# A change to a kernel

A Trainium2 kernel in Tile. Each change is traced through the code before it is run; then its result is given, and at the end why.

## The inputs

From the reference program:

~~~python
D_MODEL = 1024
BATCH = 1
SEQ = 256
DEPTH = 1
DEC_BATCH = 1
DEC_SEQ = 1024
PAST_LEN = 512
GRID_W = 64
D_RNN = 1024
N_RNN_HEADS = 4
RNN_HEAD_DIM = D_RNN // N_RNN_HEADS
RNN_CONV_W = 4
RNN_CONV_LEFT = 2
RGLRU_C = 8.0
D_HY = 1024
HY_ORDER = 2
HY_CONV_W = 3
HY_CONV_LEFT = 1
HY_EMB_BANDS = 16
HY_EMB_DIM = 1 + 2 * HY_EMB_BANDS
HY_FILTER_HIDDEN = 64
HY_DECAY_TARGET = 1e-2
HY_FAST_DECAY_PCT = 0.3
HY_SLOW_DECAY_PCT = 1.5
HY_MIN_DECAY = math.log(HY_DECAY_TARGET) / HY_SLOW_DECAY_PCT
HY_MAX_DECAY = math.log(HY_DECAY_TARGET) / HY_FAST_DECAY_PCT
D_IN = 2 * D_RNN + 3 * D_HY + 2 * D_MODEL
N_KEYS = 128
N_EXPERTS = N_KEYS * N_KEYS
PEER_HEADS = 8
PEER_KEY_DIM = 256
PEER_HALF = PEER_KEY_DIM // 2
PEER_TOPK = 16
PEER_TOKEN_BLOCK = 128
DN_ALPHA = (2.0 * DEPTH) ** 0.25
DN_BETA = (8.0 * DEPTH) ** -0.25
LN_EPS = 1e-5
kernel_name = "hybrid_rglru_hyena_peer_prefix_step"
~~~

## The kernel

This version passes the check below. Parts that the changes do not touch are left out, as marked.

~~~python
import math
from contextlib import ExitStack
import numpy as np
import concourse.bass as bass
import concourse.tile as tile
from concourse import mybir
from concourse._compat import with_exitstack
from concourse.masks import make_identity
F32 = mybir.dt.float32
F32R = mybir.dt.float32r
I32 = mybir.dt.int32
U32 = mybir.dt.uint32
# ... lines 13 to 16 left out
P = 128
D = 1024
# ... lines 19 to 21 left out
TOPK = 16
ALPHA = 2.0 ** 0.25
EPS = 1e-5
GRID_W = 64
BANDS = 16
PAIRS = [(a, 16 // (a + 1)) for a in range(8)]
# ... lines 28 to 34 stand in the diff
    out = []
    for name, start, stop, each in segments:
        for i in range(start, stop):
            out.append((int(first), (name, i)))
# ... lines 39 to 47 stand in the diff
        self.tt = nt // P
        self.cn = min(nt, 512)
        self.chunks = list(range(0, nt, self.cn))
        self.small = nt <= 2 * P
        self.w = 1 if self.small else 2
        self.cw = 512 // self.w
        self.groups = _time_groups(nt)
        self.route = {}
def _time_groups(L):
    if L == 2 * P:
        return [[(0, 1)], [(L - 1, -1)]]
    Q, H = L // 4, L // 2
    n = [(0, 1), (Q - 1, -1)]
    flip = lambda top: [(top - a, -d) for a, d in n]
    return [n, flip(H - 1), [(H + a, d) for a, d in n], flip(L - 1)]
def _steps(start, d):
    if d > 0:
        return slice(start, start + P)
    e = start - P
    return slice(start, e if e >= 0 else None, -1)
@with_exitstack
def body(ctx, tc, A, O):
    nc = tc.nc
# ... lines 71 to 83 stand in the diff
    nc.gpsimd.iota(iota_k[:], pattern=[[1, NK]], base=0, channel_multiplier=0, allow_small_or_imprecise_dtypes=True)
    def numbers(pool, n, w):
        t = pool.tile([P, n, w], BF, name=f"numbers{n}")
        nc.vector.tensor_copy(t[:], iota_k[:, 0:n, None].to_broadcast([P, n, w]))
        return t
    ALL = slice(None)
    def const(name, shape, dt=F32):
        t = cp.tile(list(shape), dt, name="c_" + name)
        nc.sync.dma_start(t[:], A[name])
        return t
    count = {"bank": 0, "lo": 0}
    def bank(s, banks=None):
        n = count["bank"] = count["bank"] + 1
        banks = banks or s.banks
        return banks[n % len(banks)].tile([P, 512], F32, tag="bank", name=f"bank{n}")
    def mm(out, terms):
        ops = []
        for l, r in terms:
            if len(l) == 1:
                ops.append((l[0], r[0]))
            else:
                ops += [(l[0], r[0]), (l[0], r[1]), (l[1], r[0])]
        for i, (l, r) in enumerate(ops):
            nc.tensor.matmul(out, l, r, start=(i == 0), stop=(i == len(ops) - 1))
# ... lines 108 to 114 left out
    def behind(ins, earlier):
        if earlier is not None:
            tc.add_manual_dep(ins.ins, earlier.ins.name, mybir.DependencyInfo(mybir.DependencyClass.NoSync, mybir.DependencyReason.DATA), reason="order")
        return ins
# ... lines 119 to 126 left out
        at = [m for first, m in pace if first <= i]
        if at:
            tc.add_manual_dep(ins.ins, marks[at[-1]].name, mybir.DependencyInfo(mybir.DependencyClass.NoSync, mybir.DependencyReason.DATA), reason="pace")
    def elt(share):
        count["lo"] += 1
        n = count["lo"]
        return nc.gpsimd if int(n * share) != int((n - 1) * share) else nc.vector
    def split_into(hi, lo, src, eng):
        nc.scalar.activation(hi, src, AF.Copy)
        note(eng, eng.tensor_tensor(lo, src, hi.bitcast(F32), op=ALU.subtract))
    def split(pool, src, shape, tag, bufs=None, eng=None):
        hi = pool.tile(list(shape), F32R, tag=tag + "h", name=tag + "h", bufs=bufs)
        lo = pool.tile(list(shape), F32R, tag=tag + "l", name=tag + "l", bufs=bufs)
        split_into(hi[:], lo[:], src, eng or nc.gpsimd)
        return hi, lo
    def operand(pool, s, raw, shape, tag, bufs=None, eng=None):
        return (raw,) if s.native else split(pool, raw[:], shape, tag, bufs=bufs, eng=eng)
    def run(steps):
        for _ in steps:
            pass
    def sub(op, *idx):
        return tuple(o[idx] for o in op)
    def dram(name, shape, dt=F32):
        return dp.tile(list(shape), dt, name="d_" + name)
    for s in (SP, SQ):
        s.X1, s.H2, s.SD = dram("X1" + s.name, [s.nt, D]), dram("H2" + s.name, [s.nt, D]), [dram(f"SD{s.name}{i}", [s.nt, 4 * NK]) for i in range(NH // 2)]
    def tpool(s, name, bufs=1):
        return tc.tile_pool(name=name + s.name, bufs=bufs, side=s.side, reuse_waits="tile")
# ... lines 155 to 160 left out
    cond = cp.tile([P, KT, 2], F32, name="cond")
    nc.sync.dma_start(cond[:], A["cond"])
    csg = cp.tile([P, KT, 2], F32, name="csg")
# ... lines 164 to 170 stand in the diff
                nc.sync.dma_start(b[:], A["b_ada"][:, cs].to_broadcast([2, 512]))
                ps = bank(SP)
                for h in range(4):
                    w = ap_.tile([P, 2, 512], F32, tag="w", name="w", bufs=4)
                    nc.sync.dma_start(w[:], A["w_ada"][n][:, h * 2:(h + 1) * 2, :])
                    for k in range(2):
                        nc.tensor.matmul(ps[0:2, :], cond[:, h * 2 + k, :], w[:, k, :], start=(h + k == 0), stop=(h * 2 + k == 7))
                m = ap_.tile([2, 512], F32, tag="m", name="m")
                nc.vector.tensor_tensor(m[:], ps[0:2, :], b[:], op=ALU.add)
                nc.sync.dma_start(mod_d[:, cs], m[:])
    def columns(dst, lo, hi):
        with nc.allow_non_contiguous_dma(reason="small column vectors"):
            for c in range(2):
                nc.sync.dma_start(dst[:, c, :], mod_d[c, lo * D:hi * D].rearrange("(j p) -> p j", p=P))
# ... lines 185 to 194 left out
    rgb = const("rnn_gate_b", [P, 4, 8])
    ln1 = const("ln1", [P, 2, 8])
    lam = const("rnn_lambda", [P, 2, 8])
    h0 = const("state", [P, 2, 8])
    cneg = cp.tile([P, 2, 8], F32, name="cneg")
    with tc.tile_pool(name="lam", bufs=1, reuse_waits="tile") as lp:
        def lt(n):
            return lp.tile([P, 2, 8], F32, name="lt_" + n)
        ab, y, z, s2, acc, rl = (lt(n) for n in ("ab", "y", "z", "s2", "acc", "rl"))
# ... lines 204 to 218 left out
    class Matrices(dict):
        def __init__(self, s, pool):
            self.s, self.pool = s, pool
        def __missing__(self, n):
            a = A[n + self.s.name]
            parts = [a] if self.s.native else [a[0], a[1]]
            self[n] = tuple(self.pool.tile(list(p.shape), F32 if self.s.native else F32R, name=f"k{n}{i}") for i, p in enumerate(parts))
            for t, p in zip(self[n], parts):
                (nc.sync if self.s.native else nc.gpsimd).dma_start(t[:], p)
            return self[n]
# ... lines 229 to 233 left out
    def wide(pool, s, tag, bufs):
        return pool.tile([P, s.w, s.cw], F32, tag=tag, name=tag, bufs=bufs)
# ... lines 236 to 296 left out
        nc.vector.tensor_scalar(t, ps, b, f, op0=ALU.add, op1=ALU.mult)
# ... lines 298 to 306 left out
    def hidden(s, outer):
        L = s.nt
        h2 = outer.tile([65, L + 1], F32, name="h2")
        h2r = outer.tile([65, L + 1], F32, name="h2r")
        nc.vector.memset(h2[:], 1.0)
        with tpool(s, "hid") as pool:
            zT = pool.tile([33, L], F32, name="zT")
            nc.sync.dma_start(zT[:], A["z" + s.name])
            w1 = pool.tile([33, 64], F32, name="w1")
            nc.sync.dma_start(w1[:], A["hy_ffn_w1"])
            w2 = pool.tile([64, 64], F32, name="w2")
            nc.sync.dma_start(w2[:], A["hy_ffn_w2"])
            bf = pool.tile([64, 3], F32, name="bf")
            nc.sync.dma_start(bf[:], A["hy_ffn_c"])
            h1 = pool.tile([64, L], F32, name="h1")
            n = s.cn
            for src, w, dst, b in ((zT, w1, h1, 0), (h1, w2, h2, 1)):
                for t0 in s.chunks:
                    ps = bank(s)
                    mm(ps[0:64, :n], [((w[:],), (src[:, t0:t0 + n],))])
                    sin_layer(pool, ps[0:64, :n], dst[0:64, t0:t0 + n], bf[:, b:b + 1], bf[:, 2:3], n)
        nc.vector.tensor_copy(h2r[:, ::-1], h2[:])
        def rows(start, d, off):
            a = start + off if d > 0 else L - (start + off)
            return (h2 if d > 0 else h2r)[:, a:a + P]
        return rows
    def filters(s, C, h2, share):
        nf = s.tt
        s.KD = dram("K" + s.name, [2, nf, 2, P, D])
        s.K0 = dram("K0" + s.name, [2, s.w, P, D])
        with tpool(s, "filt") as fp:
            rot = fp.tile([P, nf + s.w, 4], F32, name="rot")
            nc.sync.dma_start(rot[:], A["rot" + s.name])
            for c0 in range(0, D, s.cw):
                cs = slice(c0, c0 + s.cw)
                w3 = fp.tile([65, 4, s.cw], F32, tag="w3", name="w3")
                nc.sync.dma_start(w3[:], A["hy_ffn_w3"].rearrange("k (a c) -> k a c", a=4)[:, :, cs])
                sk = fp.tile([1, 2, s.cw], F32, tag="sk", name="sk")
                nc.sync.dma_start(sk[:], A["hy_skip"][:, :, cs])
                for o in range(2):
                    va, vb = [], []
                    for g, group in enumerate(s.groups):
                        f = []
                        for h in range(2):
# ... lines 351 to 365 stand in the diff
                    ops = folds(fp, s, vb, [n for b in blocks(s) for n in b[7]], share, 4, 8)
# ... lines 367 to 373 stand in the diff
                                nc.vector.scalar_tensor_tensor(k[:, i, :], x[:, h], rot[:, col + i, kx:kx + 1], k[:, i, :], op0=ALU.mult, op1=ALU.add)
                            nc.sync.dma_start(dst.rearrange("i p c -> p i c"), k[:])
                        turn(pc, pss, 0, 1, u * s.w, s.KD[o, us, 0, :, cs])
                        if u == 0:
                            turn(pc, pss, 0, 1, nf, s.K0[o, :, :, cs])
                        turn(pss, pc, 2, 3, u * s.w, s.KD[o, us, 1, :, cs])
    def weights(pool, s, src, tag="w", bufs=2, eng=None, ahead=None):
        raw = pool.tile([P, KT, P], F32, tag=tag + "r", name=tag + "r", bufs=ahead or (3 if s.native else 2))
        nc.sync.dma_start(raw[:], src)
        return operand(pool, s, raw, [P, KT, P], tag, bufs=bufs, eng=eng)
    def project(s):
        nt, n = s.nt, s.cn
        s.XC = [dram(f"XC{s.name}{m}", [P, nt]) for m in range(8)]
        s.GG = [dram(f"GG{s.name}{m}", [P, nt]) for m in range(8)]
        s.GM = [dram(f"GM{s.name}{m}", [P, nt]) for m in range(16)]
        s.HY = [dram(f"HY{s.name}{i}", [len(s.groups), s.w, P, D]) for i in range(3)]
        with tpool(s, "proj") as pp:
            hop = []
            with tpool(s, "prep", 2) as hp:
                for k in range(KT):
                    shape = [P, nt]
                    op = (pp.tile(shape, F32, name=f"h{k}"),) if s.native else tuple(pp.tile(shape, F32R, name=f"h{k}{i}") for i in "hl")
                    for t0 in s.chunks:
                        ts = slice(t0, t0 + n)
# ... lines 398 to 404 left out
                        nc.scalar.activation(h, x[:], AF.Identity, scale=sc1p[:, s.c, k:k + 1], bias=modc[:, s.c, k:k + 1])
                        if not s.native:
                            split_into(op[0][:, ts], op[1][:, ts], h, nc.vector)
                    hop.append(op)
            def conv(pss, wcol, bcol, width, left, m, alternate=False):
                xp = pp.tile([P, nt + 3], F32, tag="xp", name="xp", bufs=2)
                nc.vector.memset(xp[:, 0:left], 0.0)
                nc.vector.memset(xp[:, nt + left:nt + width - 1], 0.0)
                for t0, ps in zip(s.chunks, pss):
                    nc.scalar.activation(xp[:, left + t0:left + t0 + n], ps[:, :n], AF.Copy)
                acc = pp.tile([P, nt], F32, tag="acc", name="acc", bufs=2)
                nc.scalar.activation(acc[:], xp[:, 0:nt], AF.Identity, scale=wcol[:, m, 0:1], bias=bcol[:, m:m + 1])
                for k in range(1, width):
                    w = wcol[:, m, k:k + 1]
                    if k < width - 1 or not alternate:
                        nc.vector.scalar_tensor_tensor(acc[:], xp[:, k:k + nt], w, acc[:], op0=ALU.mult, op1=ALU.add)
                        continue
                    res = pp.tile([P, s.tt, P], F32, tag="alt", name="alt", bufs=1)
                    xv = xp[:, k:k + nt].rearrange("p (b t) -> p b t", t=P)
# ... lines 424 to 426 left out
                    acc = res
                return acc
            tiles_t = [(g, i, st, d) for g, group in enumerate(s.groups) for i, (st, d) in enumerate(group)]
# ... lines 430 to 436 stand in the diff
                    for q in range(nn):
                        g, i, st, d = tiles_t[b0 + q]
                        nc.tensor.transpose(ps[:, q * P:(q + 1) * P], acc[:, min(st, st + d * (P - 1)) // P, :], ident[:])
                    nc.scalar.activation(tr[:, b0:b0 + nn, :].rearrange("p a b -> p (a b)"), ps[:, :nn * P], AF.Copy)
# ... lines 441 to 448 stand in the diff
                    ps = bank(s)
                    mm(ps[:, :n], [(sub(w, ALL, k), sub(hop[k], ALL, slice(t0, t0 + n))) for k in range(KT)])
                    pss.append(ps)
                while late:
                    to_time(*late.pop())
                if m < 8:
                    acc = conv(pss, rcw, rcb, 4, 2, m)
                    nc.sync.dma_start(s.XC[m][:], acc[:])
                elif m < 16 or m >= 40:
                    g = pp.tile([P, nt], F32, tag="acc", name="gg", bufs=2)
                    for t0, ps in zip(s.chunks, pss):
                        nc.scalar.activation(g[:, t0:t0 + n], ps[:, :n], AF.Gelu_apprx_tanh if m < 16 else AF.Sigmoid)
                    nc.sync.dma_start((s.GG[m - 8] if m < 16 else s.GM[m - 40])[:], g[:])
# ... lines 462 to 538 stand in the diff
                    nc.sync.dma_start(O["st"][d].rearrange("(k p) -> p k", p=P), fs[:, d, :])
    def hyena(s, C, share):
        s.ZB = [dram(f"ZB{s.name}{m}", [P, s.nt]) for m in range(8)]
        G = len(s.groups)
        shape = [P, s.w, s.cw]
        flat = lambda t: t[:].rearrange("p a b -> p (a b)")
        with tpool(s, "hy") as hp:
            flatg = [(g, i, st, d) for g, group in enumerate(s.groups) for i, (st, d) in enumerate(group)]
            def convolve(cs, v, o):
                op = folds(hp, s, v, [n for b in blocks(s) for n in b[4] + b[7]], share, 4, 8)
                yc, ys = {}, {}
                for u, pc, pss in analyse(s, C, op, op):
                    K = []
                    for q in range(2):
                        k = wide(hp, s, f"k{q}", 2)
                        nc.sync.dma_start(k[:], s.KD[o, u * s.w:(u + 1) * s.w, q, :, cs].rearrange("i p c -> p i c"))
                        K.append(k)
                    if u == 0:
                        k = wide(hp, s, "k2", 1)
                        nc.sync.dma_start(k[:], s.K0[o, :, :, cs].rearrange("i p c -> p i c"))
                        K.append(k)
                    for dst, x0, k0, x1, k1, fn in ((yc, pc, K[0], pss, K[1], ALU.subtract), (ys, pc, K[1], pss, K[-1] if u == 0 else K[0], ALU.add)):
                        a, b = wide(hp, s, "ya", 2), wide(hp, s, "yb", 1)
                        nc.vector.tensor_tensor(flat(a), x0[:], flat(k0), op=ALU.mult)
                        nc.vector.tensor_tensor(flat(b), x1[:], flat(k1), op=ALU.mult)
                        elt(share).tensor_tensor(a[:], a[:], b[:], op=fn)
                        if s.native:
                            t = wide(hp, s, "y", 2 * G)
                            nc.scalar.activation(t[:], a[:], AF.Copy)
                            dst[u] = (t,)
                        else:
                            dst[u] = split(hp, a[:], shape, "y", bufs=9, eng=elt(share))
                z = [None] * G
                for ga, gb, sym, anti in synthesise(s, C, yc, ys):
                    e = wide(hp, s, "ya", 2)
                    nc.scalar.activation(flat(e), anti[:], AF.Copy)
                    for g, fn in ((ga, ALU.add), (gb, ALU.subtract)):
                        x = wide(hp, s, "x", 2)
                        nc.sync.dma_start(x[:], s.HY[o][g, :, :, cs].rearrange("i p c -> p i c"))
# ... lines 578 to 584 stand in the diff
                for c in range(s.cw // P):
                    for b0 in range(0, s.tt, 4):
                        nn = min(4, s.tt - b0)
                        zt = hp.tile([P, nn // s.w, s.w * P], F32, tag="zt", name="zt", bufs=1 if s.native else 4)[:].rearrange("p a b -> p (a b)")
                        ps = bank(s)
# ... lines 590 to 596 left out
            if not s.native:
# ... lines 598 to 600 left out
            for c1 in range(0, D, 2 * s.cw):
                pair = [(c0, slice(c0, c0 + s.cw)) for c0 in (c1, c1 + s.cw)]
                v = {}
                for c0, cs in pair:
                    v[c0] = []
                    for g in range(G):
                        t = wide(C.pool, s, "v", G)
                        nc.sync.dma_start(t[:], s.HY[2][g, :, :, cs].rearrange("i p c -> p i c"))
                        v[c0].append(t)
                for o in range(2):
                    for c0, cs in pair:
# ... lines 612 to 614 left out
                        if o:
                            late.append((c0, v[c0]))
            store(*late.pop())
    def channel_product(pool, s, wname, op, use, chunks, lead=2):
        for ms in [range(lead)] + [[m] for m in range(lead, KT)]:
# ... lines 620 to 626 stand in the diff
            for m, t0, ps, _ in outs:
                use(m, t0, ps[:, :s.cn])
    def branch(s, which, pool, zpools, keep):
        src = s.ZB if which else s.ZA
        if which == 0:
            s.YA = [dram(f"YA{s.name}{m}", [P, s.nt]) for m in range(KT)]
        shape = [P, s.cn]
        op = [{} for _ in range(KT)]
        for k in range(KT):
            for t0 in s.chunks:
                z = (zpools[t0] if s.native else pool).tile(shape, F32, tag=f"z{k}" if s.native else "zr", name="z", bufs=1 if s.native else 2)
                nc.sync.dma_start(z[:], src[k][:, t0:t0 + s.cn])
                op[k][t0] = sub(operand(zpools[t0], s, z, shape, f"z{k}_{t0 if zpools[t0] is pool else 0}", eng=elt(0.5)), ALL)
        res = [{} for _ in range(KT)]
        def use(m, t0, ps):
            ts = slice(t0, t0 + s.cn)
            g = (keep[t0] if which and s.native else pool).tile(shape, F32, tag=f"y{m}" if which and s.native else "g", name="g", bufs=1 if which and s.native else 3)
            nc.sync.dma_start(g[:], s.GM[which * 8 + m][:, ts])
            nc.vector.tensor_tensor(g[:], ps, g[:], op=ALU.mult)
            if not which:
                nc.sync.dma_start(s.YA[m][:, ts], g[:])
                return
            y = pool.tile(shape, F32, tag="y", name="y", bufs=3)
            nc.sync.dma_start(y[:], s.YA[m][:, ts])
            nc.gpsimd.tensor_tensor(g[:], g[:], y[:], op=ALU.add)
            res[m][t0] = sub(operand(keep[t0], s, g, shape, f"z{m}_0", eng=elt(0.5)), ALL)
        channel_product(pool, s, ("w_branch_a", "w_branch_b")[which], op, use, s.chunks)
        return res
    def output(s, t0, pool, y, rp, tag):
        RT = [None] * KT
        ts = slice(t0, t0 + s.cn)
# ... lines 658 to 678 left out
    def first_norm(s, t0, RT, zp, parts):
# ... lines 680 to 687 left out
        for b in blocks:
# ... lines 689 to 700 left out
            for q in range(2):
# ... lines 702 to 708 left out
                for i in range(4):
                    k = q * 4 + i
                    o = mine[0][0][0][:, k, mine[0][1]] if s.native else h[:, i, :]
                    nc.scalar.activation(o, ps[:, i * P:(i + 1) * P], AF.Identity, scale=n2c[:, s.c, 0, k:k + 1], bias=n2c[:, s.c, 1, k:k + 1])
                if not s.native:
                    for T, tr in mine:
                        split_into(T[0][:, ks, tr], T[1][:, ks, tr], h[:], nc.vector)
# ... lines 716 to 723 left out
    def queries(s, T, off, b0, nb, zp):
        n = nb * P
        skT = zp.tile([P, 2, NK], F32, tag="skT", name="skT")
        nc.sync.dma_start(skT[:], A["sub_keysT"])
        def scores(m, q):
            ps = bank(s)
            for c in range(nb):
                mm(ps[:, c * P:(c + 1) * P], [((q[:, c * P:(c + 1) * P],), (skT[:, m % 2, :],))])
            sc = zp.tile([P, nb, P], F32, tag="sc", name="sc", bufs=2)
            nc.scalar.activation(sc[:].rearrange("p a b -> p (a b)"), ps[:, :n], AF.Copy)
            nc.sync.dma_start(s.SD[m // 4][b0 * P:b0 * P + n, m % 4 * P:(m % 4 + 1) * P].rearrange("(a p) c -> p a c", p=P), sc[:])
# ... lines 735 to 741 stand in the diff
            while late:
                scores(*late.pop())
            q = zp.tile([P, n], F32, tag="q", name="q", bufs=2)
            nc.scalar.activation(q[:], ps[:, :n], AF.Copy)
            late.append((m, q))
        scores(*late.pop())
    def new_T(pool, s, nb):
        if s.native:
            return (pool.tile([P, KT, nb * P], F32, name="hT"),)
        return (pool.tile([P, KT, nb * P], F32R, name="hTh"), pool.tile([P, KT, nb * P], F32R, name="hTl"))
    def route(s, b, peer, places):
        rows = slice(b * P, (b + 1) * P)
        v = peer.tile([P, 2 * NH, TOPK], F32, tag="v", name="v", bufs=2)
        iu = peer.tile([P, 2 * NH, TOPK], U32, tag="iu", name="iu", bufs=2)
        for g in range(2 * NH):
            if g % 4 == 0:
                S = peer.tile([P, 4, NK], F32, tag="S", name="S", bufs=2 if s is SQ else 3)
# ... lines 759 to 801 left out
        g = keep.tile([P, NH, TOPK], F32, name="gw" + tail)
# ... lines 803 to 809 left out
    def routes(s, blocks, rp, places):
        for b in blocks:
            s.route[b] = route(s, b, rp, places)
# ... lines 813 to 828 left out
        sc, of = statistics(pool, st[:], EPS)
# ... lines 830 to 863 left out
    def spread(s, b, gp, stage, keys4, GD):
# ... lines 865 to 870 left out
        ps = bank(s)
# ... lines 872 to 875 left out
        tr = gp.tile([P, 2, P], F32, tag="tr", name="tr", bufs=2)
# ... lines 877 to 879 left out
        for t0 in range(0, P, 4):
# ... lines 881 to 901 left out
    def first_layer(s, T, n, pool, bufs, share):
        U = table(pool, A["peer_uT"][n].rearrange("p k e -> p (k e)"), "u", bufs, 2, elt(share))
        a = pool.tile([P, DB * P], F32, tag="a", name="a", bufs=2)
        for t0 in range(0, DB * P, HALF):
            ts = slice(t0, t0 + HALF)
# ... lines 907 to 910 left out
    def dense(s, T, GD, AD, pool, accs):
# ... lines 912 to 920 left out
        def weighted(n):
            gt = pool.tile([P, DB * P], F32, tag="gt", name="gt", bufs=3)
            nc.sync.dma_start(gt[:], GD[n])
            if n < PRE * 4:
# ... lines 925 to 928 left out
            nc.vector.tensor_tensor(gt[:], a[:], gt[:], op=ALU.mult)
            return split(pool, gt[:], [P, DB * P], "w", bufs=6, eng=elt(WSHARE))
        last, todo = None, []
        for c in range(33):
            W, V = [], []
            for e in range(4):
                if c < 32:
                    W.append(weighted(4 * c + e))
                if e < 2:
                    for b in todo[:3]:
                        second_layer(c - 1, *last, b)
                    todo = todo[3:]
                if c < 32 and e > 0:
                    for i in ((0,), (1, 2), (3,))[e - 1]:
                        V.append(table(pool, A["peer_v"][c * 512 + i * P:c * 512 + (i + 1) * P, :], "v", 4, 2, elt(0.5)))
            last, todo = (W, V), list(range(DB))
# ... lines 945 to 954 stand in the diff
    columns(m2c, 3, 5)
    nc.vector.tensor_scalar(m2c[:, :, 8:16], m2c[:, :, 8:16], 1.0, None, op0=ALU.add)
    for c in range(2):
# ... lines 958 to 975 stand in the diff
            with tpool(SP, "br") as bp:
                y = branch(SP, 1, bp, {0: bp}, {0: yz})
            with tpool(SP, "mn") as zp:
                with tpool(SP, "mo") as bp:
                    RT = output(SP, 0, bp, y, zp, lambda m: (f"RT{m}", "RT"))
                first_norm(SP, 0, RT, zp, [(T, 0, SP.tt)])
# ... lines 982 to 999 stand in the diff
    with tpool(SQ, "ya") as ya:
        with tpool(SQ, "yb") as yb:
            halves = {0: ya, 512: yb}
            with tpool(SQ, "br") as bp:
                branch(SQ, 0, bp, halves, None)
# ... lines 1005 to 1011 stand in the diff
                RT1 = output(SQ, 512, wp, y, ya, lambda m: (f"z{m}_0h", f"z{m}_0h"))
        with tpool(SQ, "tg") as tp:
            Tg = new_T(tp, SQ, 4)
            with tpool(SQ, "qr") as wp:
                with tpool(SQ, "mn") as zp:
                    first_norm(SQ, 512, RT1, zp, [(Td, 0, DB), (Tg, 4, 4)])
                queries(SQ, Td, 0, 0, 4, wp)
# ... lines 1019 to 1034 stand in the diff
        dense(SQ, Td, GD, AD, vp, accs)
    experts(SP, range(SP.tt), O["yp"], peer)
    experts(SQ, range(DB, SQ.tt), O["ys"], peer)
# ... lines 1038 to 1042 left out
def _parts(v):
    v = v.astype(np.float32)
    u = v.view(np.uint32)
    hi = ((u + 0x7FF + ((u >> 12) & 1)) & np.uint32(0xFFFFF000)).view(np.float32)
    return hi, v - hi
def _fold(L, name):
    H = L // 2
# ... lines 1050 to 1059 left out
    else:
        Q = L // 4
# ... lines 1062 to 1081 left out
    W = P * (1 if L == 2 * P else 2)
# ... lines 1083 to 1092 left out
def _hyena_tables(L):
# ... lines 1094 to 1100 left out
    lo, hi = math.log(1e-2) / 1.5, math.log(1e-2) / 0.3
    deltas = np.abs(np.linspace(lo, hi, D, dtype=f4))
    dec = np.exp(-tn[:, None] * deltas[None, :])
    dec = np.concatenate([dec, np.zeros((1, D), f4)], axis=0)
# ... lines 1105 to 1123 left out
def _layout(i):
# ... lines 1125 to 1137 left out
    o["w_in"] = wtiles(a["w_in"][0], P)
# ... lines 1139 to 1145 left out
    gw = a["rnn_gate_w"][0].reshape(4, 4, 2, P, 2, P)
# ... lines 1147 to 1161 left out
def kernel(**inputs):
# ... lines 1163 to 1167 left out
    A = {n: nc.dram_tensor("in_" + n, a.shape, mybir.dt.from_np(a.dtype), kind="ExternalInput").ap() for n, a in arrays.items()}
# ... lines 1169 to 1174 left out
~~~

## The check

Each version is built for the chip and then run in the instruction-level simulator with its race detector on. The run must end, and the outputs must be finite and agree with the reference within bounds. A version can fail by a data race, a semaphore race, a deadlock, NaN or inf, wrong values, a read of memory that it has not written, or a refusal by the build. The simulator fills memory that was never written with NaN and refuses most reads of bytes that still belong to an earlier tile. Tile gives a tile its slot at its first write; tiles of one tag take their slots in the order in which the code first writes them, while other ready work may be reordered; a deadlock over slots is found when the kernel is built.

## Change 1, to the kernel above

~~~diff
--- before.py
+++ after.py
@@ -28,7 +28,8 @@
 NCAND = 50
 NEG = -3.0e38
 DB = 5
-PRE = 8
+PRE = 16
+AB, TURN, DEC = 8, 4, 4
 HALF = DB * P // 2
 WSHARE = 0.5
 def _pace(first, *segments):
@@ -39,9 +40,9 @@
             first += each
     return out
 SCANS = (10, 14, 18, 22, 26, 30, 34, 38, 41)
-ORDER = (0, 1, 2, 3, 4, 5, 6, 7)
+ORDER = (0, 5, 1, 2, 3, 4, 6, 7)
 PACE = {"P": _pace(290, ("hy", 0, 32, 2), ("w_branch_a", 0, 8, 1), ("w_branch_b", 0, 8, 2), ("w_out", 0, 16, 2), ("query", 0, 32, 2)),
-        "Q": _pace(0, ("spread", 60, 80, 2))}
+        "Q": _pace(0, ("spread", 16, 80, 2))}
 class Stream:
     def __init__(self, name, nt, c, native, side):
         self.name, self.nt, self.c, self.native, self.side = name, nt, c, native, side
@@ -71,13 +72,13 @@
     PSUM = bass.MemoryType.PSUM
     cp = ctx.enter_context(tc.tile_pool(name="cp", bufs=1, reuse_waits="tile"))
     dp = ctx.enter_context(tc.tile_pool(name="dp", bufs=1, space=bass.MemoryType.DRAM))
-    ps0, ps1, ps2 = (ctx.enter_context(tc.tile_pool(name=f"ps{i}", bufs=n, space=PSUM)) for i, n in enumerate((3, 3, 2)))
+    pa, pb, pc, pd = (ctx.enter_context(tc.tile_pool(name="ps" + n, bufs=2, space=PSUM)) for n in "abcd")
+    everywhere = [pa, pb, pc, pd]
     rout = ctx.enter_context(tc.tile_pool(name="rout", bufs=1, side="right", reuse_waits="tile"))
     SP = Stream("P", 256, 0, True, "right")
     SQ = Stream("Q", 1024, 1, False, "left")
-    SP.first = SP.second = [ps0]
-    SQ.first, SQ.second = [ps0], [ps2]
-    SP.banks, SQ.banks = [ps0], [ps1, ps2, ps1, ps2, ps1]
+    SP.banks = SP.first = SP.second = [pa]
+    SQ.banks, SQ.first, SQ.second = [pd], [pa], [pc]
     ident = cp.tile([P, P], F32, name="ident")
     make_identity(nc, ident[:])
     iota_k = rout.tile([P, NK], F32, name="iota_k")
@@ -164,7 +165,7 @@
     nc.scalar.activation(csg[:], cond[:], AF.Sigmoid)
     nc.vector.tensor_tensor(cond[:], cond[:], csg[:], op=ALU.mult)
     def modulation(lo, hi):
-        with tc.tile_pool(name=f"ada{lo}", bufs=2, side="right", reuse_waits="tile") as ap_:
+        with tc.tile_pool(name=f"ada{lo}", bufs=2, side="left" if lo else "right", reuse_waits="tile") as ap_:
             for n in range(lo, hi):
                 cs = slice(n * 512, (n + 1) * 512)
                 b = ap_.tile([2, 512], F32, tag="b", name="b")
@@ -351,15 +352,15 @@
                             ps = bank(s, s.second)
                             for i, (st, d) in enumerate(group):
                                 mm(ps[:, i * s.cw:(i + 1) * s.cw], [((h2(st, d, h),), (w3[:, 2 * h + o, :],))])
-                            dec = wide(fp, s, "dec", 2 if s.small else 6)
+                            dec = wide(fp, s, "dec", 2 if s.small else DEC)
                             nc.sync.dma_start(dec[:], A["dec" + s.name][g, h, :, :, cs])
-                            t = wide(fp, s, "f", 3 if s.small else 6)
+                            t = wide(fp, s, "f", 3 if s.small else DEC)
                             nc.vector.tensor_tensor(t[:].rearrange("p a b -> p (a b)"), ps[:], dec[:].rearrange("p a b -> p (a b)"), op=ALU.mult)
                             if g == 0 and h == 0:
                                 nc.vector.tensor_tensor(t[0:1, 0, :], t[0:1, 0, :], sk[:, o, :], op=ALU.add)
                             f.append(t)
                         for lst, op in ((va, ALU.add), (vb, ALU.subtract)):
-                            t = wide(fp, s, "ab", 4 if s.small else 12)
+                            t = wide(fp, s, "ab", 4 if s.small else AB)
                             elt(share).tensor_tensor(t[:], f[0][:], f[1][:], op=op)
                             lst.append(t)
                     opc = folds(fp, s, va, [n for b in blocks(s) for n in b[4]], share, 4, 8)
@@ -367,7 +368,7 @@
                     for u, pc, pss in analyse(s, C, opc, ops):
                         us = slice(u * s.w, (u + 1) * s.w)
                         def turn(x, y, kx, ky, col, dst):
-                            k = wide(fp, s, "turn", 4 if s.small else 8)
+                            k = wide(fp, s, "turn", 4 if s.small else TURN)
                             for i in range(s.w):
                                 h = slice(i * s.cw, (i + 1) * s.cw)
                                 nc.scalar.activation(k[:, i, :], y[:, h], AF.Copy, scale=rot[:, col + i, ky:ky + 1])
@@ -430,7 +431,7 @@
             order = list(range(0, 16)) + list(range(32, 40)) + list(range(16, 32)) + list(range(40, 56))
             def to_time(acc, c):
                 ch = (c % 8) * P
-                tr = pp.tile([P, s.tt, P], F32, tag="tr", name="tr", bufs=2 if s.native else 1)
+                tr = pp.tile([P, s.tt, P], F32, tag="tr", name="tr", bufs=2 if s is SP else 1)
                 for b0 in range(0, s.tt, 4):
                     nn = min(4, s.tt - b0)
                     ps = bank(s)
@@ -441,8 +442,8 @@
                 nc.sync.dma_start(s.HY[c // 8][:, :, :, ch:ch + P].rearrange("g i p c -> p (g i) c"), tr[:])
             late = []
             for count, m in enumerate(order):
-                w = weights(pp, s, A["w_in"][m], ahead=3)
-                if not s.native:
+                w = weights(pp, s, A["w_in"][m], ahead=3, eng=elt(0.5) if s is SP else None)
+                if s is SQ:
                     mark("w_in")
                 pss = []
                 for t0 in s.chunks:
@@ -462,77 +463,76 @@
                 else:
                     late.append((conv(pss, hcw, hcb, 3, 1, m - 16, True), m - 16))
                 yield count
-    def rglru(s):
+    def rglru(s, rp):
         nt, n = s.nt, s.cn
         nch = len(s.chunks)
         s.ZA = [dram(f"ZA{s.name}{m}", [P, nt]) for m in range(8)]
         if s is SP:
             fs = cp.tile([P, 2, 8], F32, name="fs")
         done = None
-        with tc.tile_pool(name="rg" + s.name, bufs=1, side="right", reuse_waits="tile") as rp:
-            for hd in range(4):
-                xo = []
-                def conv_out(k):
-                    x = rp.tile([P, nt], F32, tag=f"x{k}" if s.native else "x", name="x")
-                    nc.sync.dma_start(x[:], s.XC[2 * hd + k][:])
-                    return x
+        for hd in range(4):
+            xo = []
+            def conv_out(k):
+                x = rp.tile([P, nt], F32, tag=f"x{k}" if s.native else "x", name="x")
+                nc.sync.dma_start(x[:], s.XC[2 * hd + k][:])
+                return x
+            for k in range(2):
+                xo.append(operand(rp, s, conv_out(k), [P, nt], f"xo{k}"))
+            for j in range(2):
+                m = 2 * hd + j
+                gw = []
                 for k in range(2):
-                    xo.append(operand(rp, s, conv_out(k), [P, nt], f"xo{k}"))
-                for j in range(2):
-                    m = 2 * hd + j
-                    gw = []
-                    for k in range(2):
-                        gr = rp.tile([P, 4, P], F32, tag=f"gr{k}" if s.native else "gr", name="gr")
-                        nc.sync.dma_start(gr[:], A["rnn_gate_w"][m][:, k])
-                        gw.append(operand(rp, s, gr, [P, 4, P], f"gw{k}"))
-                    xj = xo[j][0] if s.native else conv_out(j)
-                    yield m
-                    hs = [rp.tile([P, nt], F32, tag=f"hs{d}", name="hs") for d in range(2)]
-                    for step in range(nch):
-                        ch = (step, nch - 1 - step)
-                        ts = [slice(s.chunks[c], s.chunks[c] + n) for c in ch]
-                        gates, aa, th = {}, {}, {}
-                        for d in range(2):
-                            for gt in range(2):
-                                dg = d * 2 + gt
-                                t = gates[d, gt] = rp.tile([P, n], F32, tag=f"g{d}{gt}", name="g", bufs=2 if s.native else 1)
-                                ps = bank(s)
-                                mm(ps[:, :n], [(sub(gw[k], ALL, dg), sub(xo[k], ALL, ts[d])) for k in range(2)])
-                                last = behind(nc.scalar.activation(t[:], ps[:, :n], AF.Sigmoid, bias=rgb[:, dg, m:m + 1]), done)
-                        done = last
-                        for d in range(2):
-                            cn = cneg[:, d, m:m + 1]
-                            r = gates[d, 0]
-                            a = aa[d] = rp.tile([P, n], F32, tag=f"a{d}", name="a", bufs=2 if s.native else 1)
-                            t = th[d] = rp.tile([P, n], F32, tag=f"t{d}", name="t", bufs=2 if s.native else 1)
-                            behind(nc.scalar.activation(a[:], r[:], AF.Exp, scale=cn), done)
-                            last = behind(nc.scalar.activation(t[:], r[:], AF.Tanh, scale=cn), done)
-                            nc.scalar.activation(r[:], a[:], AF.Square)
-                            nc.vector.scalar_tensor_tensor(t[:], r[:], 1.0, t[:], op0=ALU.add, op1=ALU.mult)
-                        done = last
-                        for d in range(2):
-                            t, i, a, h = th[d], gates[d, 1], aa[d], hs[d]
-                            last = behind(nc.scalar.activation(t[:], t[:], AF.Sqrt, scale=-1.0), done)
-                            nc.gpsimd.tensor_tensor(i[:], i[:], xj[:, ts[d]], op=ALU.mult)
-                            nc.vector.tensor_tensor(i[:], i[:], t[:], op=ALU.mult)
-                            lo, hi = ts[d].start, ts[d].stop
-                            if d == 0:
-                                init = h[:, lo - 1:lo] if step else (0.0 if s is SP else h0[:, d, m:m + 1])
-                                nc.vector.tensor_tensor_scan(h[:, lo:hi], a[:], i[:], init, op0=ALU.mult, op1=ALU.add)
-                            else:
-                                init = h[:, hi:hi + 1] if step else (0.0 if s is SP else h0[:, d, m:m + 1])
-                                rev = slice(hi - 1, lo - 1 if lo else None, -1)
-                                nc.vector.tensor_tensor_scan(h[:, rev], a[:, ::-1], i[:, ::-1], init, op0=ALU.mult, op1=ALU.add)
-                            if s is SP and step == nch - 1:
-                                e = nt - 1 if d == 0 else 0
-                                nc.vector.tensor_copy(fs[:, d, m:m + 1], h[:, e:e + 1])
-                        done = last
-                    nc.vector.tensor_tensor(hs[0][:], hs[0][:], hs[1][:], op=ALU.add)
-                    for t0 in s.chunks:
-                        gg = rp.tile([P, n], F32, tag="gg", name="gg")
-                        nc.sync.dma_start(gg[:], s.GG[m][:, t0:t0 + n])
-                        nc.gpsimd.tensor_tensor(gg[:], gg[:], hs[0][:, t0:t0 + n], op=ALU.mult)
-                        nc.sync.dma_start(s.ZA[m][:, t0:t0 + n], gg[:])
+                    gr = rp.tile([P, 4, P], F32, tag=f"gr{k}" if s.native else "gr", name="gr")
+                    nc.sync.dma_start(gr[:], A["rnn_gate_w"][m][:, k])
+                    gw.append(operand(rp, s, gr, [P, 4, P], f"gw{k}"))
+                xj = xo[j][0] if s.native else conv_out(j)
+                yield m
+                hs = [rp.tile([P, nt], F32, tag=f"hs{d}", name="hs") for d in range(2)]
+                for step in range(nch):
+                    ch = (step, nch - 1 - step)
+                    ts = [slice(s.chunks[c], s.chunks[c] + n) for c in ch]
+                    gates, aa, th = {}, {}, {}
+                    for d in range(2):
+                        for gt in range(2):
+                            dg = d * 2 + gt
+                            t = gates[d, gt] = rp.tile([P, n], F32, tag=f"g{d}{gt}", name="g", bufs=2 if s.native else 1)
+                            ps = bank(s)
+                            mm(ps[:, :n], [(sub(gw[k], ALL, dg), sub(xo[k], ALL, ts[d])) for k in range(2)])
+                            last = behind(nc.scalar.activation(t[:], ps[:, :n], AF.Sigmoid, bias=rgb[:, dg, m:m + 1]), done)
+                    done = last
+                    for d in range(2):
+                        cn = cneg[:, d, m:m + 1]
+                        r = gates[d, 0]
+                        a = aa[d] = rp.tile([P, n], F32, tag=f"a{d}", name="a", bufs=2 if s.native else 1)
+                        t = th[d] = rp.tile([P, n], F32, tag=f"t{d}", name="t", bufs=2 if s.native else 1)
+                        behind(nc.scalar.activation(a[:], r[:], AF.Exp, scale=cn), done)
+                        last = behind(nc.scalar.activation(t[:], r[:], AF.Tanh, scale=cn), done)
+                        nc.scalar.activation(r[:], a[:], AF.Square)
+                        nc.vector.scalar_tensor_tensor(t[:], r[:], 1.0, t[:], op0=ALU.add, op1=ALU.mult)
+                    done = last
+                    for d in range(2):
+                        t, i, a, h = th[d], gates[d, 1], aa[d], hs[d]
+                        last = behind(nc.scalar.activation(t[:], t[:], AF.Sqrt, scale=-1.0), done)
+                        nc.gpsimd.tensor_tensor(i[:], i[:], xj[:, ts[d]], op=ALU.mult)
+                        nc.vector.tensor_tensor(i[:], i[:], t[:], op=ALU.mult)
+                        lo, hi = ts[d].start, ts[d].stop
+                        if d == 0:
+                            init = h[:, lo - 1:lo] if step else (0.0 if s is SP else h0[:, d, m:m + 1])
+                            nc.vector.tensor_tensor_scan(h[:, lo:hi], a[:], i[:], init, op0=ALU.mult, op1=ALU.add)
+                        else:
+                            init = h[:, hi:hi + 1] if step else (0.0 if s is SP else h0[:, d, m:m + 1])
+                            rev = slice(hi - 1, lo - 1 if lo else None, -1)
+                            nc.vector.tensor_tensor_scan(h[:, rev], a[:, ::-1], i[:, ::-1], init, op0=ALU.mult, op1=ALU.add)
+                        if s is SP and step == nch - 1:
+                            e = nt - 1 if d == 0 else 0
+                            nc.vector.tensor_copy(fs[:, d, m:m + 1], h[:, e:e + 1])
+                    done = last
+                nc.vector.tensor_tensor(hs[0][:], hs[0][:], hs[1][:], op=ALU.add)
+                for t0 in s.chunks:
+                    gg = rp.tile([P, n], F32, tag="gg", name="gg")
+                    nc.sync.dma_start(gg[:], s.GG[m][:, t0:t0 + n])
+                    nc.gpsimd.tensor_tensor(gg[:], gg[:], hs[0][:, t0:t0 + n], op=ALU.mult)
+                    nc.sync.dma_start(s.ZA[m][:, t0:t0 + n], gg[:])
         if s is SP:
             with nc.allow_non_contiguous_dma(reason="final states"):
                 for d in range(2):
@@ -578,7 +578,7 @@
                         t = z[g] = wide(hp, s, "z", 2 * G)
                         nc.vector.tensor_tensor(flat(t), sym[:], flat(e), op=fn)
                         note(nc.gpsimd, nc.gpsimd.tensor_tensor(t[:], t[:], x[:], op=ALU.mult))
-                        if not s.native:
+                        if s is SQ:
                             mark("hy")
                 return z
             def store(c0, z):
@@ -620,7 +620,7 @@
             outs = []
             for m in ms:
                 w = weights(pool, s, A[wname][m], ahead=3)
-                if not s.native:
+                if s is SQ:
                     mark(wname)
                 outs += [(m, t0, bank(s), [(sub(w, ALL, k), op[k][t0]) for k in range(KT)]) for t0 in chunks]
             together([(ps[:, :s.cn], terms) for _, _, ps, terms in outs])
@@ -735,7 +735,7 @@
         late = []
         for m in range(16):
             w = weights(zp, s, A["w_query"][m])
-            if not s.native:
+            if s is SQ:
                 mark("query")
             ps = bank(s)
             mm(ps[:, :n], [(sub(w, ALL, k), sub(T, ALL, k, slice(off, off + n))) for k in range(KT)])
@@ -945,10 +945,14 @@
     modulation(0, 4)
     columns(modc, 0, 2)
     nc.vector.tensor_scalar(sc1p[:], modc[:, :, 8:16], 1.0, None, op0=ALU.add)
+    SP.native = False
+    run(project(SP))
+    SP.native = True
+    SP.side = "left"
+    SP.banks = SP.second = [pb]
     with tpool(SP, "fc") as fp:
-        C = Matrices(SP, fp)
-        filters(SP, C, hidden(SP, fp), 0.3)
-    run(project(SP))
+        filters(SP, Matrices(SP, fp), hidden(SP, fp), 0.3)
+    SP.side = "right"
     modulation(4, 12)
     columns(g1c, 2, 3)
     nc.vector.tensor_scalar(g1c[:], g1c[:], 1.0 / ALPHA, None, op0=ALU.mult)
@@ -958,18 +962,21 @@
         for i in range(2):
             nc.vector.tensor_tensor(n2c[:, c, i, :], m2c[:, c, 8:16], ln1[:, i, :], op=ALU.mult)
         nc.vector.tensor_tensor(n2c[:, c, 1, :], n2c[:, c, 1, :], m2c[:, c, 0:8], op=ALU.add)
+    with tpool(SP, "rg") as rp:
+        SP.banks = [pa]
+        run(rglru(SP, rp))
+        SP.banks = [pb]
+        with tpool(SP, "hc") as fp:
+            hyena(SP, Matrices(SP, fp), 0.3)
+    SP.banks = [pa]
+    with tpool(SP, "br") as bp:
+        branch(SP, 0, bp, {0: bp}, None)
     with tpool(SQ, "fc") as fp:
         C = Matrices(SQ, fp)
         for n in ("C0", "S0", "C1", "Oc"):
             C[n]
-        banks, SQ.banks = SQ.banks, [ps1]
         filters(SQ, C, hidden(SQ, fp), 0.5)
-        SQ.banks = banks
-    with tpool(SP, "br") as bp:
-        run(rglru(SP))
-        branch(SP, 0, bp, {0: bp}, None)
-    with tpool(SP, "hc") as fp:
-        hyena(SP, Matrices(SP, fp), 0.3)
+    SP.banks = SP.first = SP.second = [pa, pb]
     with tpool(SP, "tp") as fp:
         T = new_T(fp, SP, SP.tt)
         with tpool(SP, "yz") as yz:
@@ -982,18 +989,21 @@
         with tpool(SP, "qr") as zp:
             queries(SP, T, 0, 0, SP.tt, zp)
     peer = ctx.enter_context(tc.tile_pool(name="peer", bufs=1, side="right", reuse_waits="tile"))
-    scans, banks = rglru(SQ), SQ.banks
-    for n in project(SQ):
-        if n in (4, 9):
-            with tpool(SP, "rt") as rp:
-                routes(SP, [n // 5], rp, numbers(rp, NCAND, TOPK))
-        if n in SCANS:
-            SQ.banks = [ps0]
-            next(scans, None)
-            SQ.banks = banks
-    SQ.banks = [ps0]
-    run(scans)
-    SQ.banks = [ps0, ps1, ps2, ps0, ps1, ps2, ps0, ps1]
+    SQ.banks, scans = [pc, pd], None
+    with ExitStack() as rgc:
+        for n in project(SQ):
+            if n in (4, 9):
+                with tpool(SP, "rt") as rp:
+                    routes(SP, [n // 5], rp, numbers(rp, NCAND, TOPK))
+            if n in SCANS:
+                SQ.banks = [pa, pb]
+                if scans is None:
+                    scans = rglru(SQ, rgc.enter_context(tc.tile_pool(name="rgQ", bufs=1, side="right", reuse_waits="tile")))
+                next(scans, None)
+                SQ.banks = [pc, pd]
+        SQ.banks = [pa, pb]
+        run(scans)
+    SQ.banks = everywhere
     with tc.tile_pool(name="hcQ", bufs=1, side="right", reuse_waits="tile") as fp:
         hyena(SQ, Matrices(SQ, fp), 0.4)
     GD, AD = dram("GD", [P, NK, DB * P]), dram("AD", [PRE * 4, P, DB * P])
@@ -1005,7 +1015,7 @@
                 y = branch(SQ, 1, bp, {0: bp, 512: bp}, halves)
             dpool = ctx.enter_context(tc.tile_pool(name="dense_x", bufs=1, side="right", reuse_waits="tile"))
             Td = new_T(dpool, SQ, DB)
-            SQ.banks = [ps1]
+            SQ.banks, SQ.first, SQ.second = [pc, pd], [pa], [pb]
             with tpool(SQ, "w") as wp, tpool(SQ, "rt") as rp, tpool(SQ, "mn") as zp:
                 RT0 = output(SQ, 0, wp, y, rp, lambda m: (f"RT{m}", "RT"))
                 first_norm(SQ, 0, RT0, zp, [(Td, 0, DB)])
@@ -1019,16 +1029,16 @@
                 queries(SQ, Tg, 0, 4, 4, wp)
     with (tc.tile_pool(name="rq", bufs=1, side="right", reuse_waits="tile") as rq, tc.tile_pool(name="sp", bufs=1, side="right", reuse_waits="tile") as sp,
           tc.tile_pool(name="stage", bufs=1, side="right", reuse_waits="tile") as stage, tc.tile_pool(name="dU", bufs=1, reuse_waits="tile") as up):
-        SQ.banks = [ps0]
+        SQ.banks = [pa, pb]
         places, keys4 = numbers(rq, NCAND, TOPK), numbers(sp, NK, 4)
         for b in ORDER:
             routes(SQ, [b], rq, places)
             if b < DB:
                 spread(SQ, b, sp, stage, keys4, GD)
-        SQ.banks = [ps1, ps2, ps1, ps2, ps1]
+        SQ.banks = [pc, pd]
         for n in range(PRE * 4):
             nc.sync.dma_start(AD[n], first_layer(SQ, Td, n, up, 2, 1)[:])
-    SQ.banks = [ps0, ps1, ps2, ps0, ps1, ps2, ps0, ps1]
+    SQ.banks = everywhere
     ap_ = ctx.enter_context(tc.tile_pool(name="acc", bufs=1, reuse_waits="tile"))
     accs = [ap_.tile([P, D], F32, name=f"acc{b}") for b in range(DB)]
     with tc.tile_pool(name="dV", bufs=1, reuse_waits="tile") as vp:
~~~

### Trace

1. The hunks in order.
- `PRE` goes from 8 to 16, which sizes `AD` and the `first_layer` loop. New slot counts are `AB, TURN, DEC = 8, 4, 4`.
- `ORDER` moves block 5 to second place, and the Q pace starts at spread mark 16.
- The PSUM pools change from 3+3+2 slots to `pa, pb, pc, pd` with 2 slots each, all under tag "bank".
- `modulation(4, 12)` takes the left side.
- The SQ tags in `filters` shrink: "dec" 6 to 4, "f" 6 to 4, "ab" 12 to 8, "turn" 8 to 4.
- The "tr" bufs and the `mark` calls now test the stream, not `native`. `weights` in `project` gets an engine for SP.
- `rglru` takes its pool from the caller; its body is unchanged.
- The driver runs `project(SP)` with split operands and reorders the phases. "rgQ" opens through an `ExitStack`, and the bank lists change for each phase.

2. PSUM space. Each bank tile is [128, 512] fp32, 2 KiB per partition, and 4 × 2 = 8 slots. The Trainium skill, "PSUM — Partial Sum Buffer", gives 8 banks of 2 KiB per partition, so the pools fill PSUM exactly.

3. `project(SP)` with `native = False` and banks `[pa]`. There is one chunk of 256 columns.
- `hop` becomes F32R pairs written by `split_into`.
- `elt(0.5)` returns GpSimd or VectorE. Its operands `raw` and `hi` are SBUF tiles, legal for both engines.
- Trip m=0 takes one bank, which `conv` drains on ScalarE.
- A hyena trip writes its bank, then `to_time` takes a second bank for the previous `acc`. That makes two live tiles in two slots. The transpose bank is drained by the copy into `tr`, which needs nothing later.
- `XC`, `GG`, `GM` and `HY` are F32 whatever `native` is, so the later native readers find the same layout.

4. `filters(SP)` with banks and `second` on `[pb]`, `first` on `[pa]`. Each filter matmul bank is read at once by the multiply into "f". The small-stream counts (2, 3, 4, 4) are unchanged. `analyse` is left out, so its banks are not traced.

5. SBUF slots in `filters(SQ)`, which has 4 groups.
- "dec" is read by the next line and freed, so 4 slots suffice.
- "f" holds two tiles per group until the add and the subtract, 2 ≤ 4.
- "ab" gets two tiles per group, so g=0..3 makes 8 tiles in `va` and `vb`, all live until `folds`. That equals `AB = 8`.
- Can the ninth tile (o=1, g=0) block? It waits until `folds` has read one of the eight, and `folds` reads only the first eight tiles.
- "turn" has at most three tiles per u, each stored by its own DMA, which fits in 4.

6. Write before read under the new order.
- `project(SP)` needs `modc` and `sc1p`, both written above it.
- `rglru(SP)` reads `XC` and `GG` from `project(SP)`.
- `hyena(SP)` reads `KD` and `K0` from `filters(SP)` and `HY` from the projection.
- `branch(SP, 0)` reads `ZA`, traced earlier in `rglru`.
- `AD` has 64 entries. The loop writes n=0..63, and `weighted` selects `n < PRE * 4`.
- `ORDER` still holds 0..7, so `spread` runs for blocks 0 to 4.

7. Pool nesting. The SP "rt" pools open and close at n=4 and n=9, before "rgQ" opens at n=10. "rgQ" (right side) closes after `run(scans)`. "projQ" is on the left side, so the two lifetimes do not cross on one side. SP's "hc" closes inside "rg".

8. Banks in `project(SQ)` with `[pc, pd]`. The pool is `banks[n % 2]` with one global counter.
- A trip takes two banks with consecutive n, one from each pool.
- `to_time` has `s.tt` = 8 and takes two more, again one from each pool.
- That is four live tiles in four slots. The transposes read the previous `acc` and are drained into `tr`, independent of `pss`.
- The `rglru` step takes four gate banks from `[pa, pb]`, each drained by its sigmoid.

9. `hyena(SQ)` and `branch(SQ)` on `everywhere`. In `channel_product` the first group is `range(lead)` = m 0, 1, with chunks 0 and 512. That gives four banks with consecutive n, one from each pool, and all four fit. `SQ.first, SQ.second` are `[pa], [pc]` with two slots each, where `first` had three before. Whether `analyse` and `synthesise` hold more than two `first` tiles depends on lines that are left out.

10. `output(SQ)` with `[pc, pd]`. The previous list `[ps1]` had three slots and the new one has four. If the omitted body calls `channel_product` with one chunk, the lead group needs two banks, one per pool. `branch(SP, 0)` on `[pa]` has a lead group of m 0, 1 with one chunk, so two banks in exactly two slots. `together` fills both before `use` drains them, and `branch(SP, 1)` gets four slots.

11. Cross-stream sharing.
- Tiles of one tag are first written in code order, so `pa` serves SP's `rglru`, SP's `branch`, and later SQ's `rglru`.
- Could a pace edge make an earlier tile wait on a later one? The P pace ties paced instructions to marks "hy", "w_branch" and later ones. The lines that select which instructions get paced are left out.
- The changed conditions keep SP's non-native projection from setting marks.
- With `("spread", 16, 80, 2)`, paced work waits for spread marks. `spread` uses `[pa, pb]` and `first_layer` uses `[pc, pd]`. The spread therefore never needs a slot that a `first_layer` holds.
- Spread reads routing results and not `AD`, so the edge points one way.

12. SBUF size. The SP "rg" and "hc" pools now overlap in lifetime on the right side, and the split projection doubles `hop` to 8 × 2 × 1 KiB = 16 KiB. The SQ filter pool shrinks by 2+2+4+4 = 12 wide tiles, 24 KiB. The total cannot be formed, because `folds` and the matrix shapes are left out.

13. Weighing. No printed line shows a fault. Among the tightest places are "ab", which holds exactly 8 live tiles in 8 slots, and the lead group of `branch(SP, 0)` on `[pa]`, which holds exactly two banks. The first closes on `AB = 8` against 4 groups × 2 tiles. The second closes on `lead=2` with the single chunk of SP. The remaining risks are a slot deadlock from `SQ.first` dropping to two slots, and an SBUF overflow from overlapping pools. Both depend on omitted lines. The forecast is a pass.

Verdict before the run: it passes the check (chance of passing: 57 in 100).

### Result

The version passed the check.

## Why change 1 passed

A near version deadlocked:

~~~text
DeadlockException: Deadlock detected!
Tile w3_4894 (needed by I-4895, InstDMACopy from kernel.py::344) is waiting for a slot of tag 'w3' (without tag= or offset=, a tile's tag is its name) of pool 'filtQ' (bufs=1); all of that tag's slots are held by w3_4220.
Tile ab_4293 (needed by I-4294, InstTensorTensor from kernel.py::364) is waiting for a slot of tag 'ab' (without tag= or offset=, a tile's tag is its name) of pool 'filtQ' (bufs=6); all of that tag's slots are held by ab_4239, ab_4241, ab_4257, ab_4259, ab_4275, ab_4277.
[cut]
~~~

From that version to this one (the hunks that bear on the fault; 10 others are left out):

~~~diff
--- before.py
+++ after.py
@@ -30,5 +30,5 @@
 DB = 5
 PRE = 16
-AB, TURN, DEC = 6, 6, 4
+AB, TURN, DEC = 8, 4, 4
 HALF = DB * P // 2
 WSHARE = 0.5
~~~

One of the tightest places is tag "ab" in `filters(SQ)`. `_time_groups(1024)` returns four groups. For each group, `wide(fp, s, "ab", 4 if s.small else AB)` runs twice, once for `va` and once for `vb`, so 4 × 2 = 8 tiles are written before the calls to `folds`, their first readers.

The deciding rule comes from the check's statement on Tile and from this loop. A tile takes its slot at its first write, tiles of one tag are first written in code order, and a slot comes back only after its tile's readers. `AB = 8` holds the whole set. The earlier passing kernel was protected by 12 slots.

The near version had `AB, TURN, DEC = 6, 6, 4`. Its message lists six holders, `ab_4239` to `ab_4277`, which are three pairs for g = 0, 1, 2. `ab_4293` is the seventh tile, likely `va` for g = 3, and it waits. The body of `folds` is not printed, but the deadlock shows that none of the six could be released without the missing tiles.

The `w3_4894` line is likely a consequence. `w3_4220` holds the single slot until the o = 1 matmuls read it, and those are stuck behind "ab". `AB = 7` is not run.

On a chip. No chip run of this version is shown, and a pass in the simulator leaves that open.

The trace in hindsight. Step 5 decided it: four groups × two tiles = 8 live "ab" tiles against `AB = 8`, the count that the near version missed with 6. The pass settles two doubts: two slots in `SQ.first` are enough (step 9), and the overlapping SP pools fit in SBUF (step 12). Several steps rested on left-out lines. Step 5 assumed what `folds` reads, step 10 guessed the body of `output`, and step 11 assumed what `spread` reads and which instructions are paced. Steps 4 and 9 left `analyse` and `synthesise` untraced.

To carry over. When a change lowers `bufs` for a tag whose tiles are appended to lists inside a loop and read only after it, count the tiles written before the first reader and compare that count with the slots. Do the count for each stream, against that stream's own slots.
